# A change to a kernel

A Trainium2 kernel in Tile. Each change is traced through the code before it is run; then its result is given, and at the end why.

## The inputs

From the reference program:

~~~python
D_MODEL = 1024
BATCH = 1
SEQ = 512
DEPTH = 2
DEC_BATCH = 1
DEC_SEQ = 32
PAST_LEN = 512
CHUNK = 64
N_EVEN = (DEPTH + 1) // 2
N_ODD = DEPTH // 2
MIX_WIDTH = D_MODEL
SB_WIDTH = MIX_WIDTH // 2
SB_HEAD_DIM = 64
N_SB_HEADS = SB_WIDTH // SB_HEAD_DIM
SB_SCALE = SB_HEAD_DIM ** -0.5
Q_BLOCK = 128
D_RNN = MIX_WIDTH // 2
N_LRU_BLOCKS = 8
LRU_BLOCK = D_RNN // N_LRU_BLOCKS
CONV_W = 4
LRU_C = 8.0
IN_WIDTH = 3 * SB_WIDTH + 2 * D_RNN
POOL_WINDOWS = (2, 4, 8, 16)
N_POOL_GROUPS = len(POOL_WINDOWS)
POOL_GROUP = D_MODEL // N_POOL_GROUPS
POOL_BUF = max(POOL_WINDOWS) - 1
D_FF = -(-8 * D_MODEL // (3 * 256)) * 256
EPS = 1e-6
kernel_name = "stickbreak_rglru_pool_streaming_step"
_drawn_inputs = setup_inputs
def setup_inputs(seed: int = 0) -> dict:
    key = jax.random.key(seed)
    ks = jax.random.split(key, 32)
    def nrm(k, shape, scale=1.0):
        return jax.random.normal(k, shape, jnp.float32) * scale
    a0 = jax.random.uniform(ks[14], (N_EVEN, D_RNN), jnp.float32, minval=0.9, maxval=0.999) ** (1.0 / LRU_C)
    return {
        "x_prompt": nrm(ks[0], (BATCH, SEQ, D_MODEL)),
        "x_sample": nrm(ks[1], (DEC_BATCH, DEC_SEQ, D_MODEL)),
        "cache_sb_k": nrm(ks[2], (N_EVEN, DEC_BATCH, PAST_LEN, N_SB_HEADS, SB_HEAD_DIM)),
        "cache_sb_v": nrm(ks[3], (N_EVEN, DEC_BATCH, PAST_LEN, N_SB_HEADS, SB_HEAD_DIM)),
        "state_lru_h": nrm(ks[4], (N_EVEN, DEC_BATCH, D_RNN), 0.5),
        "state_lru_conv": nrm(ks[5], (N_EVEN, DEC_BATCH, CONV_W - 1, D_RNN)),
        "state_pool": nrm(ks[6], (N_ODD, DEC_BATCH, POOL_BUF, D_MODEL)),
        "hyb_w_in": nrm(ks[7], (N_EVEN, D_MODEL, IN_WIDTH), D_MODEL ** -0.5),
        "hyb_conv_w": nrm(ks[8], (N_EVEN, CONV_W, D_RNN), CONV_W ** -0.5),
        "hyb_conv_b": nrm(ks[9], (N_EVEN, D_RNN), 0.01),
        "hyb_rg_w": nrm(ks[10], (N_EVEN, N_LRU_BLOCKS, LRU_BLOCK, LRU_BLOCK), LRU_BLOCK ** -0.5),
        "hyb_rg_b": nrm(ks[11], (N_EVEN, D_RNN), 0.01),
        "hyb_ig_w": nrm(ks[12], (N_EVEN, N_LRU_BLOCKS, LRU_BLOCK, LRU_BLOCK), LRU_BLOCK ** -0.5),
        "hyb_ig_b": nrm(ks[13], (N_EVEN, D_RNN), 0.01),
        "hyb_lambda": jnp.log(a0) - jnp.log1p(-a0),
        "hyb_w_out": nrm(ks[15], (N_EVEN, MIX_WIDTH, D_MODEL), MIX_WIDTH ** -0.5),
        "pool_w": nrm(ks[16], (N_ODD, N_POOL_GROUPS, POOL_GROUP, POOL_GROUP), POOL_GROUP ** -0.5),
        "pool_scale": 1.0 + nrm(ks[17], (N_ODD, D_MODEL), 0.1),
        "norm_mix": 1.0 + nrm(ks[18], (DEPTH, D_MODEL), 0.1),
        "norm_ffn": 1.0 + nrm(ks[19], (DEPTH, D_MODEL), 0.1),
        "ffn_gate": nrm(ks[20], (DEPTH, D_MODEL, D_FF), D_MODEL ** -0.5),
        "ffn_up": nrm(ks[21], (DEPTH, D_MODEL, D_FF), D_MODEL ** -0.5),
        "ffn_down": nrm(ks[22], (DEPTH, D_FF, D_MODEL), D_FF ** -0.5),
        "norm_final": 1.0 + nrm(ks[23], (D_MODEL,), 0.1),
    }
def setup_inputs(seed=0):
    import zlib
    import numpy as np
    out = dict(_drawn_inputs(seed))
    spreads = {}
    factors = {'hyb_rg_b': 8.0, 'hyb_ig_b': 8.0}
    for name, (base, spread) in spreads.items():
        noise = np.random.default_rng([zlib.crc32(name.encode()), seed]).standard_normal(out[name].shape)
        drawn = base * np.exp(spread * noise) if base else spread * noise
        out[name] = __import__('jax').numpy.asarray(drawn.astype(out[name].dtype))
    for name, factor in factors.items():
        out[name] = (out[name] * factor).astype(out[name].dtype)
    return out
~~~

## The kernel

This version passes the check below. Parts that the changes do not touch are left out, as marked.

~~~python
import math
from contextlib import ExitStack
import concourse.bass as bass
import concourse.tile as tile
from concourse import mybir
from concourse.masks import make_identity
from concourse._compat import with_exitstack
F32 = mybir.dt.float32
F32R = mybir.dt.float32r
AF = mybir.ActivationFunctionType
ALU = mybir.AluOpType
P = 128
NS, NP = 32, 512
T = NS + NP
HN = T // 2
HALVES = ((0, slice(0, HN)), (1, slice(HN, T)))
LAST = (slice(0, NS + 256), slice(NS + 256, T))
D = 1024
KD = D // P
NH, DH = 8, 64
DR = 512
DFF = 2816
EPS = 1e-6
LT = 547
WINDOWS = (2, 4, 8, 16)
# ... lines 26 to 33 left out
):
    nc = tc.nc
    ve, ac, gp, pe = nc.vector, nc.scalar, nc.gpsimd, nc.tensor
    cst = ctx.enter_context(tc.tile_pool(name="cst", bufs=1))
    big = ctx.enter_context(tc.tile_pool(name="big", bufs=1))
    s2 = ctx.enter_context(tc.tile_pool(name="s2", bufs=2))
    psm = ctx.enter_context(tc.tile_pool(name="psm", bufs=2, space=bass.MemoryType.PSUM))
    pguard = tc.tile_pool(name="pacc", bufs=2, space=bass.MemoryType.PSUM, reuse_waits="tile")
    pacc = pguard.__enter__()
    def opened(name, side, bufs=1):
        guard = tc.tile_pool(name=name, bufs=bufs, side=side, reuse_waits="tile")
        return guard, guard.__enter__()
    lg, lp = opened("lp", "left")
    sl = ctx.enter_context(tc.tile_pool(name="sl", bufs=1, side="right"))
# ... lines 48 to 50 left out
    def nm(s):
        uid[0] += 1
        return f"{s}_{uid[0]}"
    def accp():
        return pacc.tile([P, 2, 512], F32, tag="acc", name=nm("acc"))
    def small(t="sm"):
        return psm.tile([P, 512], F32, tag=t, name=nm(t))
    turn = {"sA": 0, "sB": 0}
    def scr(t):
        i = turn[t] % 3 + 3 * (t == "sB")
        turn[t] += 1
        return sl.tile([P, 1024], F32, tag=f"w{i}", name=nm(t))
    rr = lambda ap: ap.bitcast(F32R)
    def half(ap):
        return ap.rearrange("p (a b) -> p a b", a=2)
    nosync = mybir.DependencyInfo(mybir.DependencyClass.NoSync, mybir.DependencyReason.DATA)
    phases = [[], []]
    def phase(table):
        ins = ac.preload_act_table_set(table).ins
        for p in phases[1]:
            tc.add_manual_dep(ins, p.name, nosync, reason="table")
        phases[0], phases[1] = [ins], []
    def act(*a, **k):
        i = ac.activation(*a, **k).ins
        for p in phases[0]:
            tc.add_manual_dep(i, p.name, nosync, reason="table")
        phases[1].append(i)
# ... lines 78 to 85 left out
    gvec = cst.tile([KD, P], F32, name="gvec")
    ac.dma_start(gvec, norm_mix[0].rearrange("(k p) -> k p", p=P))
    ident = cst.tile([P, P], F32, name="ident")
    make_identity(nc, ident)
    ones = cst.tile([P, P], F32, name="ones")
    gp.memset(ones, 1.0)
    eps = cst.tile([P, 1], F32, name="eps")
    gp.memset(eps, EPS)
    vec = cst.tile([96, P], F32, name="vec")
# ... lines 95 to 109 left out
    m01 = cst.tile([P, NS], F32, name="m01")
# ... lines 111 to 114 left out
    mone = cst.tile([P, NS], F32, name="mone")
    gp.tensor_scalar(mone, m01, -1.0, 1.0, op0=ALU.mult, op1=ALU.add)
    cols0 = cst.tile([P, KD], F32, name="cols0")
# ... lines 118 to 120 left out
    cols = cst.tile([P, 96], F32, name="cols")
    col = lambda i: cols[:, i : i + 1] if i >= KD else cols0[:, i : i + 1]
    def load_w(src, nk):
        raw = wp.tile([P, 8, P], F32, tag="raw", name=nm("raw"))
        nc.sync.dma_start(raw[:, :nk], src.rearrange("(k p) m -> p k m", p=P))
        hi = wp.tile([P, 8, P], F32R, tag="whi", name=nm("whi"))
        ac.activation(hi[:, :nk], raw[:, :nk], AF.Copy)
        lo = wp.tile([P, 8, P], F32R, tag="wlo", name=nm("wlo"))
        ve.tensor_tensor(lo[:, :nk], raw[:, :nk], hi[:, :nk].bitcast(F32), op=ALU.subtract)
        return hi, lo
    def mm3(ps, w, wi, xh, xl, first, last, parts):
        wh, wl = w
        seq = [(wh, xh), (wh, xl), (wl, xh)]
        for j, (a, b) in enumerate(seq):
            for h, s in parts:
                pe.matmul(ps[:, h, : s.stop - s.start], lhsT=a[:, wi, :], rhs=b[:, s],
                          start=first and j == 0, stop=last and j == 2)
    def gemm_steps(ps, src, xh, xl, order=None, parts=HALVES):
        n = src.shape[0] // P
        step = 8 if n == 8 else n // 2
        w = [None]
        def one(pos, j, i):
            if j == 0:
                w[0] = load_w(src[pos * P : (pos + step) * P, :], step)
            mm3(ps, w[0], i, xh[pos + i], xl[pos + i], pos + j == 0, pos + j == n - 1, parts)
        return [lambda a=(pos, j, i): one(*a)
                for pos in range(0, n, step) for j, i in enumerate(order or range(step))]
    def gemm(*a, **k):
        for f in gemm_steps(*a, **k):
            f()
    x = big.tile([P, KD, T], F32, name="x")
    def finish_rs(ss, parts):
        rt = s2.tile([P, 8], F32, tag="rt", name=nm("rt"), bufs=1)
        for r, c0, c1 in parts:
            act(rt[r, c0:c1], ss[r, c0:c1], AF.Sqrt, bias=eps[r], scale=1.0 / D)
            ve.reciprocal(rt[r, c0:c1], rt[r, c0:c1])
        return rt
    def spread(r, rt, ts):
        pb = small(), small()
        for t, s in enumerate(ts):
            n = s.stop - s.start
            o = pb[0][:, P * t : P * t + n] if t < 4 else pb[1][:, :n]
            pe.transpose(o, rt[:n, t : t + 1].to_broadcast([n, P]), ident[:n, :n])
        ac.activation(r[:, ts[0].start : ts[3].stop], pb[0], AF.Copy)
        ac.activation(r[:, ts[4]], pb[1][:, : ts[4].stop - ts[4].start], AF.Copy)
    class Norm:
        def __init__(self, gcol):
            self.gcol = gcol
            self.xh, self.xl = [], []
            self.acc = s2.tile([P, T + NS], F32, tag="nacc", name=nm("nacc"), bufs=1)[:, :T]
        def square(self, k):
            if k == 0:
                ac.activation(self.acc, x[:, k], AF.Square)
            else:
                t = s2.tile([P, T + NS], F32, tag="nsq", name=nm("nsq"), bufs=1)[:, :T]
                ac.activation(t, x[:, k], AF.Square)
                ve.tensor_add(self.acc, self.acc, t)
        def tiles(self, k):
            return [lp.tile([P, T], F32R, tag=f"x{p}{k}", name=nm("x" + p)) for p in "hl"]
        def split(self, k, f=None):
            g = col(self.gcol + k)
            h, l = self.tiles(k)
            (f or ac.activation)(h, x[:, k], AF.Copy, scale=g)
            ve.scalar_tensor_tensor(l, x[:, k], g, h.bitcast(F32), op0=ALU.mult, op1=ALU.subtract)
            self.xh.append(h)
            self.xl.append(l)
        def add(self, k):
            self.split(k)
            self.square(k)
        def rs_tok(self, parts):
            phase("sqrt_and_others")
            pr = small()
            sl = []
            for r0, c, a in parts:
                o = (slice(r0, r0 + a.shape[1]), c, c + 1)
                pe.matmul(pr[o[0], c : c + 1], lhsT=a, rhs=ones[:, 0:1], start=True, stop=True)
                sl.append(o)
            return finish_rs(pr, [(slice(0, P), 0, 4)] + sl[4:])
        def rs(self):
            r = self.r = s2.tile([P, T], F32, tag="rs", name=nm("rs"), bufs=1)
            ts = [slice(P * t, min(T, P * (t + 1))) for t in range(5)]
            rt = self.rs_tok([(0, t, self.acc[:, s]) for t, s in enumerate(ts)])
            return lambda: spread(r, rt, ts)
    class Norm2(Norm):
        def tiles(self, k):
            b = fb(k, "xs")
            return rr(b[:, :T]), rr(b[:, T:])
    class Forms(Norm):
        names = ("b11", "n1", "n2", "b21", "t3", "t4", "b22")
        def __init__(self, gcol, t0):
            super().__init__(gcol)
            self.f, self.d, self.t0 = {}, {}, t0
        def tmp(self, i):
            b = hp.tile([P, T], F32, tag=f"h{'hl'[i % 2]}{self.t0 + i // 2}", name=nm("tmp"))
            return b[:, :HN], b[:, HN:]
        def form(self, n):
            if n not in self.f:
                i = 2 * self.names.index(n)
                if i == 12:
                    b = fb(12, n)
                    b = b[:, :1088], b[:, 1088:]
                else:
                    b = fb(i, n), fb(i + 1, n)
                self.f[n] = [rr(t).rearrange("p (k c) -> p k c", k=4) for t in b]
            return self.f[n]
        def put(self, n, j, src, scale=None):
            h, l = [t[:, j] for t in self.form(n)]
            if scale is None:
                ac.activation(h, src, AF.Copy)
                ve.tensor_tensor(l, src, h.bitcast(F32), op=ALU.subtract)
            else:
                ac.activation(h, src, AF.Copy, scale=scale)
                ve.scalar_tensor_tensor(l, src, scale, h.bitcast(F32), op0=ALU.mult, op1=ALU.subtract)
# ... lines 234 to 239 left out
                d = self.d[j]
                self.put("b11", j, x0, g)
                ve.tensor_tensor(d, x0, x1, op=ALU.subtract)
                self.put("n1", j, d, g)
            else:
                d, g0 = self.d[j], col(self.gcol + j)
                (t, q), (r, _) = self.tmp(2 + 2 * (j % 3)), self.tmp(3 + 2 * (j % 3))
                ac.activation(t, x1, AF.Copy, scale=g)
                ve.scalar_tensor_tensor(q, d, g0, t, op0=ALU.mult, op1=ALU.add)
                self.put("n2", j, q, -1.0)
                self.put("b21", j, x0, g)
                ve.scalar_tensor_tensor(r, x[:, j, HN:], g0, t, op0=ALU.mult, op1=ALU.subtract)
                self.put("t3", j, r, -1.0)
                ve.scalar_tensor_tensor(q, x0, g, q, op0=ALU.mult, op1=ALU.subtract)
                self.put("t4", j, q, -1.0)
                self.put("b22", j, t)
            self.square(k)
    class LateForms(Forms):
        def block(self, k, h):
            j = k % 4
            if k >= 4 or not h:
                return [t[:, j] for t in self.form("b21" if k >= 4 and not h else "b22" if h else "b11")]
            if ("b12", j - j % 2) not in self.f:
                self.f["b12", j - j % 2] = [rr(t) for t in self.tmp2(4 + j // 2)]
            return [t[:, HN * (j % 2) : HN * (j % 2 + 1)] for t in self.f["b12", j - j % 2]]
        def tmp2(self, i):
            return [hp.tile([P, T], F32R if i > 3 else F32, tag=f"h{p}{i}", name=nm("tmp")) for p in "hl"]
        def add(self, k, at):
            gk, (j, i) = col(self.gcol + k), (k % 4, k % 4 // 2)
            bs = [(x[:, k, s], *self.block(k, h)) for h, s in HALVES]
            for src, h, _ in bs:
                ac.activation(h, src, AF.Copy, scale=gk)
            sq = self.acc if k == 0 else hp.tile([P, T], F32, tag=f"h{'hl'[k % 2]}0", name=nm("nsq"))
            ac.activation(sq, x[:, k], AF.Square)
            def low():
                for src, h, l in bs:
                    ve.scalar_tensor_tensor(l, src, gk, h.bitcast(F32), op0=ALU.mult, op1=ALU.subtract)
                if k:
                    ve.tensor_add(self.acc, self.acc, sq)
            if k == 0:
                two = lambda t: t.rearrange("p (j c) -> p j c", j=2)
                self.d, self.t, self.q = [[two(b) for b in self.tmp2(n)] for n in (2, 3, 1)]
            d, t = self.d[i][:, j % 2], self.t[i][:, j % 2]
            at(1, low)
            if k < 4:
                h, l = [b[:, j] for b in self.form("n1")]
                at(1, lambda: ve.tensor_tensor(d, x[:, k, :HN], x[:, k, HN:], op=ALU.subtract))
                at(2, lambda: ac.activation(h, d, AF.Copy, scale=gk))
                at(3, lambda: ve.scalar_tensor_tensor(l, d, gk, h.bitcast(F32), op0=ALU.mult, op1=ALU.subtract))
            else:
                at(1, lambda: ac.activation(t, x[:, k, HN:], AF.Copy, scale=gk))
        def sum(self, n, i, at):
            g = lambda k: col(self.gcol + k)
            d, t, q = [b[i] for b in (self.d, self.t, self.q)]
            o = d if n == "t3" else q
            h, l = [b[:, 2 * i : 2 * i + 2] for b in self.form(n)]
            def value():
                for j in range(2):
                    k = 2 * i + j
                    if n == "n2":
                        ve.scalar_tensor_tensor(q[:, j], d[:, j], g(k), t[:, j], op0=ALU.mult, op1=ALU.add)
                    elif n == "t3":
                        ve.scalar_tensor_tensor(d[:, j], x[:, k, HN:], g(k), t[:, j], op0=ALU.mult, op1=ALU.subtract)
                    else:
                        ve.scalar_tensor_tensor(q[:, j], x[:, 4 + k, :HN], g(4 + k), q[:, j], op0=ALU.mult, op1=ALU.subtract)
            at(0, value)
            at(1, lambda: ac.activation(h, o, AF.Copy, scale=-1.0))
            at(2, lambda: ve.scalar_tensor_tensor(l, o, -1.0, h.bitcast(F32), op0=ALU.mult, op1=ALU.subtract))
    warm = accp()
    for i in range(6):
        pe.matmul(warm[:, 0, :P], lhsT=ones, rhs=ones, start=True, stop=True)
    n0 = Norm(0)
    for t in range(4):
        for h in range(2):
            px = small(("sm", "z")[h])
            for k in range(4):
                pe.transpose(px[:, P * k : P * (k + 1)], xin[t][:, P * (4 * h + k) : P * (4 * h + k + 1)], ident)
            ve.tensor_copy(x[:, 4 * h : 4 * h + 4, NS + P * t : NS + P * (t + 1)], px.rearrange("p (k s) -> p k s", k=4))
    pxs = small()
    for k in range(KD):
        pe.transpose(pxs[:, NS * k : NS * (k + 1)], xsin[:NS, P * k : P * (k + 1)], ident[:NS, :NS])
    ve.tensor_copy(x[:, :, 0:NS], pxs[:, : NS * KD].rearrange("p (k s) -> p k s", k=KD))
    for k in range(KD):
# ... lines 323 to 327 left out
    ss = cst.tile([P, 8], F32, name="ss")
# ... lines 329 to 333 left out
    rs = s2.tile([P, T], F32, tag="rs", name="rs0", bufs=1)
    spread(rs, rt, [slice(NS + P * t, NS + P * (t + 1)) for t in range(4)] + [slice(0, NS)])
    rsv = half(rs)
    kcs = [lp.tile([P, 512], F32, tag=f"kc{i}", name=nm("kc")) for i in range(2)]
    bdr, bdi = [t.rearrange("p (c o) -> p c o", c=4) for t in kcs]
    for t, src in ((bdr, rg_w), (bdi, ig_w)):
        gp.memset(t, 0.0)
        wv = src[0].rearrange("(c two) i o -> two i c o", two=2)
        gp.dma_start(t[0:64, :, 0:64], wv[0])
        gp.dma_start(t[64:128, :, 64:128], wv[1])
    sp = cst.tile([P, 4], F32, name="sp")
    lq_ = cst.tile([P, 4], F32, name="lq_")
    ly = cst.tile([P, 4], F32, name="ly")
    ly2 = cst.tile([P, 4], F32, name="ly2")
# ... lines 348 to 362 left out
    spm4 = cst.tile([P, 4], F32, name="spm4")
    ve.tensor_scalar(spm4, sp, -4.0, None, op0=ALU.mult)
    sp2 = cst.tile([P, 4], F32, name="sp2")
    ve.tensor_scalar(sp2, sp, 2.0, None, op0=ALU.mult)
    gb = cst.tile([P, 8], F32, name="gb")
    ve.tensor_scalar(gb, cols[:, 68:76], 0.5, None, op0=ALU.mult)
    stt = cst.tile([P, 4, 8], F32, name="stt")
    H, lru = [], []
    for c in range(4):
        ps = accp()
        gemm(ps, W0[:, 1536 + P * c : 1536 + P * (c + 1)], n0.xh, n0.xl)
        U = scr("sA")
# ... lines 375 to 379 left out
        Y = scr("sB")
# ... lines 381 to 386 left out
        tr = hp.tile([P, 548], F32, tag=f"hh{4 + c}", name=nm("tr"))
        ti = hp.tile([P, 548], F32, tag=f"hl{c}", name=nm("ti"))
# ... lines 389 to 394 left out
        a = hp.tile([P, 548], F32, tag=f"hh{c}", name=nm("a"))
# ... lines 396 to 399 left out
    for c in range(4):
# ... lines 401 to 404 left out
        h = hp.tile([P, T], F32, tag=f"hl{4 + c}", name=nm("H"))
# ... lines 406 to 411 left out
    def states_out():
        pst = small()
        for c in range(4):
            pe.transpose(pst[:8, P * c : P * (c + 1)], stt[:, c, :], ident)
        sto = s2.tile([P, 512], F32, tag="wt", name="sto")
        ve.tensor_copy(sto[:8], pst[:8])
        gp.dma_start(h_p[0], sto[0:1])
        gp.dma_start(h_s[0], sto[1:2])
        gp.dma_start(c_p[0, 0], sto[2:5])
        gp.dma_start(c_s[0, 0], sto[5:8])
# ... lines 422 to 425 left out
    vc = [lp.tile([P, 512], F32, tag=f"vc{t}", name=nm("vc")) for t in range(4)]
# ... lines 427 to 429 left out
    def cached_k(p):
        pk = small()
        for t in range(4):
            o = 512 * (t % 2) + P * p
            pe.transpose(pk[:, P * t : P * (t + 1)], kraw[t // 2][:, o : o + P], ident)
        kc = lp.tile([P, 512], F32, tag=f"kc{p}", name=nm("kc"))
        ac.activation(kc, pk, AF.Copy)
        kcT.append(kc)
    mh = [hp.tile([P, T], F32R, tag=f"hh{p}", name=nm("mh")) for p in range(4)]
    ml = [hp.tile([P, T], F32R, tag=f"hl{p}", name=nm("ml")) for p in range(4)]
    vtm = lp.tile([P, 2048], F32, tag="vtm", name="vtm").rearrange("p (t c) -> p t c", t=4)
    vsm = lp.tile([NS, 512], F32, tag="vsm", name="vsm")
    qT, kT = [], []
    def stick(w, f):
        n = w.shape[1]
        r = f[:, ::-1]
        ve.tensor_tensor_scan(r, r, r, 1.0, op0=ALU.mult, op1=ALU.min)
        ve.tensor_mul(w[:, : n - 1], w[:, : n - 1], f[:, 1:n])
    def unit_z(p, i):
        N = P * (i + 1)
# ... lines 450 to 467 left out
    def unit_t(p, i, r):
        N = P * (i + 1)
        pw = small()
        for j in range(i + 1):
            pe.transpose(pw[:, P * j : P * (j + 1)], wts[p, i][:, r * N + P * j : r * N + P * (j + 1)], ident)
        wt = s2.tile([P, 512], F32, tag="wt", name=nm("wt"))
        ac.activation(wt[:, :N], pw[:, :N], AF.Copy)
        wts[p, i, r] = wt
    def unit_o(p, i):
        po = small()
        for r in range(2):
            for j in range(i + 1):
                pe.matmul(po[64 * r : 64 * r + 64, :P], lhsT=vtm[:, j, P * p + 64 * r : P * p + 64 * r + 64],
                          rhs=wts[p, i, r][:, P * j : P * (j + 1)], start=j == 0, stop=j == i)
        d = slice(NS + P * i, NS + P * (i + 1))
        ac.activation(mh[p][:, d], po[:, :P], AF.Copy)
        ve.tensor_tensor(ml[p][:, d], po[:, :P], mh[p][:, d].bitcast(F32), op=ALU.subtract)
    wts = {}
    def k_tok(p):
        pk = small()
        for t in range(4):
            pe.transpose(pk[:, P * t : P * (t + 1)], kT[p][:, NS + P * t : NS + P * (t + 1)], ident)
        ko = big.tile([P, 512], F32, tag="ko", name=nm("ko"))
        ac.activation(ko, pk, AF.Copy)
        nc.sync.dma_start(k_p[0, 0].rearrange("(t p) h d -> p t (h d)", p=P)[:, :, P * p : P * (p + 1)],
                          ko.rearrange("p (t c) -> p t c", t=4))
    def k_smp(p):
        pk = small()
        pe.transpose(pk[:NS, :P], kT[p][:, 0:NS], ident)
        ks = big.tile([P, 512], F32, tag="ko", name=nm("ks"))
        ac.activation(ks[:NS, :P], pk[:NS, :P], AF.Copy)
        nc.sync.dma_start(k_s[0, 0].rearrange("t h d -> t (h d)")[:, P * p : P * (p + 1)], ks[:NS, :P])
    def v_tok(p):
        pk = small()
        for t in range(4):
            pe.transpose(pk[:, P * t : P * (t + 1)], vT[p][:, NS + P * t : NS + P * (t + 1)], ident)
        ac.activation(vtm[:, :, P * p : P * (p + 1)], pk.rearrange("p (t c) -> p t c", t=4), AF.Copy)
    def v_smp(p):
        pk = small()
        pe.transpose(pk[:NS, :P], vT[p][:, 0:NS], ident)
        ac.activation(vsm[:, P * p : P * (p + 1)], pk[:NS, :P], AF.Copy)
    vT = []
    parts = {}
    def split_in(name, p, t):
        i = 4 if name == "q" else 6
        h = hp.tile([P, 512], F32R, tag=f"hh{i}", name=nm(name + "h"))
        l = hp.tile([P, 512], F32R, tag=f"hh{i + 1}", name=nm(name + "l"))
        ac.activation(h, t[:, NS:T], AF.Copy)
        ve.tensor_tensor(l, t[:, NS:T], h.bitcast(F32), op=ALU.subtract)
        parts[name, p] = h, l
    def qkv(p):
        pq, pk, pv = accp, accp, accp
        def q_out(ps):
            q = hp.tile([P, T], F32, tag=f"hh{8 + p}", name=nm("q"))
            ve.scalar_tensor_tensor(half(q[:, :T]), ps[:, :, :HN], DH ** -0.5, rsv, op0=ALU.mult, op1=ALU.mult)
            qT.append(q)
            split_in("q", p, q)
        def k_out(ps):
            k = hp.tile([P, T], F32, tag=f"hl{8 + p}", name=nm("k"))
            ve.tensor_mul(half(k[:, :T]), ps[:, :, :HN], rsv)
            kT.append(k)
            split_in("k", p, k)
        def v_out(ps):
            v = s2.tile([P, T], F32, tag=("nacc", "nsq")[p % 2], name=nm("v"), bufs=1)
            ve.tensor_mul(half(v[:, :T]), ps[:, :, :HN], rsv)
            vT.append(v)
        return [f for j, out in enumerate((q_out, k_out, v_out))
                for f in steps(W0[:, 512 * j + P * p : 512 * j + P * (p + 1)], n0.xh, n0.xl, out)]
    def steps(src, xh, xl, out, **k):
        ps = []
        def first(f):
            ps.append(accp())
            fs.extend(gemm_steps(ps[0], src, xh, xl, **k))
        fs = []
        def go(j):
            if j == 0:
                first(None)
            fs[j]()
            if j == KD - 1:
                out(ps[0])
        return [lambda j=j: go(j) for j in range(KD)]
    def v_out():
        nc.sync.dma_start(v_p[0, 0].rearrange("(t p) h d -> p t (h d)", p=P), vtm)
        nc.sync.dma_start(v_s[0, 0].rearrange("t h d -> t (h d)"), vsm)
    at = big.tile([P, P], F32, tag="at", name="at")
# ... lines 553 to 568 left out
    def sample_t(r, new):
        z = wts["s", r]
        pw = small()
        wt = s2.tile([P, 512], F32, tag="wt", name=nm("wt"))
        if new:
            pe.transpose(pw[:NS, :P], z[:, 512:T], ident)
            ac.activation(wt[:NS, :P], pw[:NS, :P], AF.Copy)
        else:
            for j in range(4):
                pe.transpose(pw[:, P * j : P * (j + 1)], z[:, P * j : P * (j + 1)], ident)
            ac.activation(wt, pw, AF.Copy)
        wts["s", r, new] = wt
    def sample_o(r):
        wt, wn = wts["s", r, 0], wts["s", r, 1]
        po = small()
        pov = po[:, :256]
        hv = lambda ap: ap.rearrange("t (p two d) -> t two p d", two=2, d=64)[:, r]
        for j in range(4):
            pe.matmul(pov, lhsT=wt[:, P * j : P * (j + 1)], rhs=hv(vc[j]), start=j == 0, stop=False)
        pe.matmul(pov, lhsT=wn[:NS, :P], rhs=hv(vsm), start=False, stop=True)
        for p in range(4):
            o = slice(32 * p, 32 * p + 32)
            ve.tensor_copy(at[o, 64 * r : 64 * r + 64], po[o, 64 * p : 64 * p + 64])
    def sample_out():
        pt = small()
        pe.transpose(pt[:, :P], at, ident)
        for p in range(4):
            ac.activation(mh[p][:, 0:NS], pt[:, NS * p : NS * (p + 1)], AF.Copy)
        for p in range(4):
            ve.tensor_tensor(ml[p][:, 0:NS], pt[:, NS * p : NS * (p + 1)], mh[p][:, 0:NS].bitcast(F32), op=ALU.subtract)
    def gate(c):
        def out(ps):
            g = hp.tile([P, T], F32, tag=f"hh{4 + c}", name=nm("G"))
            ve.tensor_mul(half(g), ps[:, :, :HN], rsv)
            t = s2.tile([P, T], F32, tag=("nacc", "nsq")[c % 2], name=nm("gt"), bufs=1)
            ac.activation(t, g, AF.Square, scale=0.044715 ** 0.5)
            ve.scalar_tensor_tensor(t, t, 1.0, g, op0=ALU.add, op1=ALU.mult)
            act(t, t, AF.Tanh, scale=(2.0 / math.pi) ** 0.5)
            ve.scalar_tensor_tensor(t, t, 1.0, g, op0=ALU.add, op1=ALU.mult)
            ve.scalar_tensor_tensor(t, t, 0.5, H[c], op0=ALU.mult, op1=ALU.mult)
            h = hp.tile([P, T], F32R, tag=f"hh{4 + c}", name=nm("mh"))
            l = hp.tile([P, T], F32R, tag=f"hl{4 + c}", name=nm("ml"))
            ac.activation(h, t, AF.Copy)
            ve.tensor_tensor(l, t, h.bitcast(F32), op=ALU.subtract)
            mh.append(h)
            ml.append(l)
        return steps(W0[:, 2048 + P * c : 2048 + P * (c + 1)], n0.xh, n0.xl, out)
    def add_x(ps, m):
        ve.tensor_add(half(x[:, m]), half(x[:, m]), ps[:, :, :HN])
    n1 = []
    def mix_out(m):
        def out(ps):
            add_x(ps, m)
            if m > 1:
                n1[0].add(m)
        return steps(w_out[0][:, P * m : P * (m + 1)], mh, ml, out, order=(4, 5, 6, 0, 1, 2, 7, 3))
# ... lines 625 to 649 left out
    lp2 = ctx.enter_context(tc.tile_pool(name="lp2", bufs=1, side="left", reuse_waits="tile"))
    def fb(i, n):
        return lp2.tile([P, 2176 if i == 12 else 1088], F32, tag=f"fb{i}", name=nm(n))
    spare, held = list(range(6)), {}
    def slot(n, dt=F32):
        i = spare.pop(0)
        t = (sl if i < 6 else sl2).tile([P, 1024], dt, tag=f"w{i}", name=nm(n))
        held[id(t)] = t, i
        return t
    def give(*ts):
        for t in ts:
            spare.append(held.pop(id(t))[1])
    v = lambda ap: ap.rearrange("p (u k m) -> p u k m", u=2, k=4)
    PAIRS = DFF // P // 2
    class Steps:
        def __init__(self):
            self.now, self.todo = 0, []
        def later(self, n, f):
            self.todo.append((self.now + n, f))
        def tick(self, sup=None):
            self.now += 1
            due = [t for t in self.todo if t[0] <= self.now]
            self.todo = [t for t in self.todo if t[0] > self.now]
            for _, f in due:
                f()
            if sup:
                sup.ahead()
        def flush(self):
            while self.todo:
                self.tick()
    beat = Steps()
    class Supply:
        def __init__(self, l, plain=False):
            self.l, self.raw, self.w, self.start = l, {}, {}, None
            self.ops = []
            for fp in range(PAIRS):
                self.base = 22 * fp - (6 if plain else 8) * bool(fp)
                (self.pair if fp or not plain else self.plain)(fp)
            self.base += 22
            self.rows(PAIRS, ((-15, -9), (-14, -8), (-12, -6), (-11, -4)))
            self.ops.sort(key=lambda o: o[0])
        def due(self, fp):
            k = (fp - 1) // 2
            fs = [f for f in (4 * k - 2, 4 * k - 1, 4 * k + 1, 4 * k) if f >= 0]
            return fs if fp else [], (0, 1) if fp == PAIRS else (1 - fp % 2,)
        def rows(self, fp, at):
            fs, hs = self.due(fp)
            for (t0, t1), (f, h) in zip(at, [(f, h) for h in hs for f in fs[::2]]):
                r = ffn_down[self.l][P * (f // 2 * 2) : P * (f // 2 * 2 + 2), 512 * h : 512 * (h + 1)]
                r = r.rearrange("(i p) c -> p i c", p=P)
                self.load(t0, (f // 2, h), lambda t, r=r: nc.sync.dma_start(t.rearrange("p (i c) -> p i c", i=2), r))
                self.split(t1, (f // 2, h), (f // 2, h))
        def row(self, f, h):
            return [t.rearrange("p (i c) -> p i c", i=2)[:, f % 2] for t in self.need((f // 2, h))]
        def op(self, at, cost, f):
            self.ops.append((self.base + at, cost, f))
        def load(self, at, n, f):
            def go():
                self.raw[n] = slot(f"r{n[0]}")
                f(self.raw[n])
            self.op(at, 1, go)
        def split(self, at, n, *drop):
            def go():
                hi, lo, raw = slot(f"h{n[0]}", F32R), slot(f"l{n[0]}", F32R), self.raw[n]
                ac.activation(hi, raw, AF.Copy)
                ve.tensor_tensor(lo, raw, hi.bitcast(F32), op=ALU.subtract)
                self.w[n] = hi, lo
                give(*[self.raw.pop(d) for d in drop])
            self.op(at, 2, go)
        def blocks(self, at, n, *which):
            def go(t):
                for b, (f, kh) in enumerate(which):
                    for u, src in enumerate((ffn_gate, ffn_up)):
                        w = src[self.l][512 * kh : 512 * (kh + 1), P * f : P * (f + 1)].rearrange("(k p) m -> p k m", p=P)
                        if b:
                            gp.dma_start(v(t)[:, u], w, accum_op=ALU.add)
                        else:
                            nc.sync.dma_start(v(t)[:, u], w)
            self.load(at, n, go)
        def add(self, at, n, a, b, *drop):
            def go():
                t = self.raw[n] = slot(f"r{n[0]}")
                ve.tensor_add(t, self.raw[a], self.raw[b])
                give(*[self.raw.pop(d) for d in drop])
            self.op(at, 1, go)
        def pair(self, fp):
            n = lambda s: (s, fp)
            f0, f1 = 2 * fp, 2 * fp + 1
            self.blocks(-19, n("t1"), (f1, 0), (f1, 1))
            self.blocks(-17, n("a11"), (f0, 0))
            self.split(-11, n("a11"))
            self.split(-9, n("t1"))
            self.add(-8, n("t2"), n("t1"), n("a11"), n("t1"), n("a11"))
            self.blocks(-6, n("t3"), (f1, 0), (f0, 0))
            self.rows(fp, ((-4, 2), (-3, 3)))
            self.split(0, n("t2"))
            self.blocks(0, n("a12"), (f0, 1))
            self.blocks(2, n("a22"), (f1, 1))
            self.split(4, n("t3"), n("t3"))
# ... lines 749 to 751 left out
            self.split(10, n("t4"), n("t4"))
        def plain(self, fp):
            for j, (t0, t1) in enumerate(((-20, -12), (-18, -10), (-9, -5), (-8, -4))):
                n = f"a{j // 2 + 1}{j % 2 + 1}", fp
                self.blocks(t0, n, (2 * fp + j // 2, j % 2))
                self.split(t1, n, n)
        def ahead(self):
            if self.start is None:
                self.start = beat.now
            while self.ops and self.ops[0][0] <= beat.now - self.start and len(spare) >= self.ops[0][1]:
                self.ops.pop(0)[2]()
        def need(self, n):
            while n not in self.w:
                self.ops.pop(0)[2]()
            return self.w[n]
        def done(self, n):
            give(*self.w.pop(n))
    supply = Supply(0)
    supply.need(("t1", 0))
    n1.append(Forms(16, 8))
    n1[0].add(0)
# ... lines 773 to 778 left out
    hp = ctx.enter_context(tc.tile_pool(name="hp2", bufs=1, side="right", reuse_waits="tile"))
    sc = ctx.enter_context(tc.tile_pool(name="sc2", bufs=2, side="right", reuse_waits="tile"))
    sl2 = ctx.enter_context(tc.tile_pool(name="sl2", bufs=1, side="right", reuse_waits="tile"))
    spare += range(6, 17)
    pone = ctx.enter_context(tc.tile_pool(name="pone", bufs=4, space=bass.MemoryType.PSUM, reuse_waits="tile"))
    def one(n):
        return pone.tile([P, 512], F32, tag="one", name=nm(n))
    ORDER = (("a11", "b11"), ("t1", "n1"), ("t2", "n2"), ("t3", "t3"), ("a12", "b21"), ("a22", "t4"), ("t4", "b22"))
    def hidden(n, t, f, hid):
        a, b = [hp.tile([P, T], F32R, tag=f"h{p}{f % 6}", name=nm("h" + p)) for p in "hl"]
        def low():
            ve.tensor_tensor(b, t, a.bitcast(F32), op=ALU.subtract)
            hid[f] = a, b
        beat.later(n, lambda: ac.activation(a, t, AF.Copy))
        beat.later(n + 1, low)
    def plain(sup, nin, hid):
        s, out = [sc.tile([P, 2 * T], F32, tag=t, bufs=1, name=nm(t)).rearrange("p (f c) -> p f c", f=2) for t in "su"]
        acc = {}
        def mm(i, us, k, bank=None):
            for u in us:
                n = f"a{i + 1}{k // 4 + 1}", 0
                wh, wl = [v(w)[:, u, k % 4] for w in sup.need(n)]
                for h in range(2):
                    if k == 0:
                        acc[i, u, h] = bank()[:, :HN]
                    bh, bl = nin.block(k, h)
                    for j, (a, b) in enumerate(((wh, bh), (wh, bl), (wl, bh))):
                        pe.matmul(acc[i, u, h], lhsT=a, rhs=b, start=k == 0 and j == 0, stop=k == KD - 1 and j == 2,
                                  skip_group_check=True)
            if k % 4 == 3 and us[-1]:
                sup.done(n)
        def gate_out(i):
            for h, c in HALVES:
                ve.tensor_mul(s[:, i, c], acc[i, 0, h], nin.r[:, c])
            beat.later(1, lambda: act(s[:, i], s[:, i], AF.Silu))
            beat.later(2, lambda: ve.tensor_mul(s[:, i], s[:, i], nin.r))
        def up_out(i):
            for h, c in HALVES:
                ve.tensor_mul(out[:, i, c], acc[i, 1, h], s[:, i, c])
            hidden(1, out[:, i], i, hid)
        return mm, gate_out, up_out
    def strassen(sup, nin, fp, hid):
        st = {}
        def product(i, u):
            if i == 0 and u == 0:
                st["s"], st["u"] = [sc.tile([P, 2 * T], F32, tag=t, bufs=1, name=nm(t)).rearrange("p (f c) -> p f c", f=2) for t in "su"]
            if i == 0:
                st["abc", u] = [sc.tile([P, HN], F32, tag=t, name=nm(t)) for t in "abc"]
            bank = "XZXXYXZ"[i]
            first = i in (0, 1, 4)
            if first:
                st[bank, u] = (small("z") if bank == "Z" else one("xy"))[:, :HN]
            o = st[bank, u]
            a, b = ORDER[i]
# ... lines 833 to 836 left out
            for n, (lt, r) in enumerate(mms):
                pe.matmul(o, lhsT=lt, rhs=r, start=first and n == 0, stop=n == 11, skip_group_check=True)
            if u:
                sup.done((a, fp))
# ... lines 841 to 843 left out
            def gate(j):
                ve.tensor_mul(s[:, j, h1], s[:, j, h1], nin.r[:, h1])
                beat.later(1, lambda: act(s[:, j], s[:, j], AF.Silu))
                beat.later(2 if j else 1, lambda: ve.tensor_mul(s[:, j], s[:, j], nin.r))
            if i == 0:
                ac.activation(pa, o, AF.Copy)
            elif i == 2:
                ac.activation(pb, o, AF.Copy)
            elif i == 3:
                ac.activation(pc, o, AF.Copy)
                Z = st["Z", u]
                beat.later(1, lambda: ve.scalar_tensor_tensor(out[:, 1, h1], Z, -1.0, pc, op0=ALU.mult, op1=ALU.subtract))
            elif i == 4:
                ve.tensor_tensor(out[:, 0, h0], o, pa, op=ALU.add)
                if not u:
                    beat.later(1, lambda: ve.tensor_mul(s[:, 0, h0], s[:, 0, h0], nin.r[:, h0]))
            elif i == 5 and u == 0:
                ve.scalar_tensor_tensor(s[:, 1, h0], o, -1.0, nin.r[:, h0], op0=ALU.mult, op1=ALU.mult)
                gate(1)
            elif i == 5:
                def up():
                    ve.scalar_tensor_tensor(out[:, 1, h0], o, -1.0, s[:, 1, h0], op0=ALU.mult, op1=ALU.mult)
                    ve.tensor_mul(out[:, 1, h1], out[:, 1, h1], s[:, 1, h1])
                beat.later(1, up)
                hidden(2, out[:, 1], 2 * fp + 1, hid)
            elif i == 6 and u == 0:
                ve.tensor_tensor(s[:, 0, h1], o, pb, op=ALU.add)
                gate(0)
            elif i == 6:
                ve.tensor_tensor(out[:, 0, h1], o, pb, op=ALU.add)
                beat.later(1, lambda: ve.tensor_mul(out[:, 0], out[:, 0], s[:, 0]))
                hidden(1, out[:, 0], 2 * fp, hid)
        return [lambda i=i, u=u: product(i, u) for i in range(7) for u in range(2)]
    def ffn(sup, nin, after=None, mid={}, last=None, first=None):
        hid = {} if first is None else first
        def down(fp):
            fs, hs = sup.due(fp)
# ... lines 881 to 897 left out
        def last_down():
            fs, _ = sup.due(PAIRS)
            groups = [(0, 1)] + [(m,) for m in range(2, KD)]
            for ms in groups:
                ps = {(m, h): one("ps")[:, :HN] for m in ms for h in range(2)}
                for i, f in enumerate(fs):
                    for (m, h), o in ps.items():
# ... lines 905 to 914 left out
                for m in ms:
                    beat.later(1, lambda m=m: after(m))
            beat.flush()
            for h in range(2):
                for f in fs[::2]:
                    sup.done((f // 2, h))
        for fp in range(PAIRS):
            if fp or first is None:
                prods, sums = strassen(sup, nin, fp, hid), down(fp)
                for n, f in enumerate(prods):
                    if (fp, n) in mid:
                        mid[fp, n]()
                    f()
                    few = len(sup.due(fp)[0]) < 4
# ... lines 929 to 933 left out
        beat.flush()
        if after:
            last_down()
        return hid
    BW = HN - NS - P
    NL = 512 - P - 3 * BW
    TS = [(NS, P)] + [(NS + P - 15 + BW * t, P) for t in range(3)] + [(T - NL - 15, NL + 15), (0, NS)]
    bm = hp.tile([P, 4 * BW], F32, name="bm").rearrange("p (g c) -> p g c", g=4)
    bf = hp.tile([P, 512], F32, name="bf").rearrange("p (g c) -> p g c", g=4)
    bl = big.tile([P, 512], F32, tag="ko", name="bl")[:, : 4 * (NL + NS)].rearrange("p (g c) -> p g c", g=4)
    def band(o, win, off):
        n = o.shape[1]
        gp.affine_select(o, o, pattern=[[1, n]], compare_op=ALU.is_ge, fill=0.0, base=off, channel_multiplier=-1)
        gp.affine_select(o, o, pattern=[[-1, n]], compare_op=ALU.is_ge, fill=0.0, base=win - 1 - off, channel_multiplier=1)
    eye = big.tile([P, P], F32, name="eye")[:, :BW]
    eyl = cst.tile([P, NL], F32, name="eyl")[: NL + 15]
# ... lines 950 to 977 left out
    def pool_load():
        wb = fb(8, "pw"), fb(9, "pw")
        pw = pool["w"] = [wb[g // 2][:, 512 * (g % 2) : 512 * (g % 2 + 1)] for g in range(4)]
        for g in range(4):
            gp.dma_start(pw[g].rearrange("p (k c) -> p k c", k=2), pool_w[0, g].rearrange("(k p) c -> p k c", p=P))
        pool["hraw"] = s2.tile([P, 512], F32, tag="wt", name="hraw")
        gp.dma_start(pool["hraw"][:120, :P], st_pool[0, 0].rearrange("t (k p) -> (t k) p", p=P))
    hist = big.tile([P, P], F32, tag="at", name="hist")[:, :120].rearrange("p (k t) -> p k t", k=KD)
# ... lines 986 to 1016 left out
    def scales(n):
        n.out = n.rs()
        phase("silu_and_others")
    ET = mybir.EngineType
    queues = {ET.PE, ET.DVE, ET.Activation, ET.SP}
    with tc.manual_schedule(engines=queues):
        ffn(supply, n1[0], after0, {(0, 3): lambda: scales(n1[0]), (0, 7): lambda: n1[0].out(), **{(2 * g + 2, 4): lambda g=g: bands(g) for g in range(4)},
                                    (PAIRS - 1, 7): pool_load,
                                    (PAIRS - 1, 12): lambda: pool_hist(0)}, lambda: [pool_hist(i) for i in (1, 2)])
# ... lines 1026 to 1028 left out
    na30 = cst.tile([P, 30], F32, name="na30")
    pst = cst.tile([P, KD, 30], F32, name="pst")
# ... lines 1031 to 1036 left out
    def pool_in(pi, t, i):
        c, n = TS[t]
        for k in range(4 * i, 4 * i + 4):
            o = pi[:n, 256 * (k // 2 % 2) : 256 * (k // 2 % 2 + 1)]
            hi, lo = pwh[:, 256 * k : 256 * (k + 1)], pwl[k // 2][:, 256 * (k % 2) : 256 * (k % 2 + 1)]
            for j, (l, r) in enumerate(((n2.xh[k], hi), (n2.xl[k], hi), (n2.xh[k], lo))):
                pe.matmul(o, lhsT=l[:, c : c + n], rhs=r, start=k % 2 == 0 and j == 0, stop=k % 2 == 1 and j == 2)
    def pool_mid(pi, t, i, eng):
        n = TS[t][1]
        o = (pts[i] if t == 5 else ptm[t][:, 512 * i : 512 * (i + 1)])[:n]
        if eng:
            ve.tensor_scalar(o, pi[:n], rt[:n, t : t + 1], None, op0=ALU.mult)
        else:
            ac.activation(o, pi[:n], AF.Copy, scale=rt[:n, t : t + 1])
    def pool_state(hf):
        pq = one("pq")
        for k in range(4):
            pe.transpose(pq[:30, P * k : P * (k + 1)], pst[:, 4 * hf + k, :], ident)
        so = s2.tile([P, 512], F32, tag="wt", name=nm("so"))
        ac.activation(so[:30], pq[:30], AF.Copy, scale=rt[:30, 6:7])
        gp.dma_start(pl_s[0, 0][:, 512 * hf : 512 * (hf + 1)], so[0:15])
        gp.dma_start(pl_p[0, 0][:, 512 * hf : 512 * (hf + 1)], so[15:30])
    n3 = LateForms(16 + 8, 0)
    todo = {}
    def after(n, f):
        todo.setdefault(step[0] + n, []).append(f)
    def due():
        step[0] += 1
        for f in todo.pop(step[0], []):
            f()
    step = [0]
    def pool_out(m):
        g, i = m // 2, m // 4
        c = slice(P * m, P * (m + 1))
        ci = slice(P * (m % 4), P * (m % 4 + 1))
        pa, pb = small("z"), small()
        for o, l, r in (
            (pa[:, NS : NS + P], ptm[0][:, c], bf[:, g]),
            (pa[:, NS + P : HN], ptm[1][:, c], bm[:, g]),
            (pb[:, :BW], ptm[2][:, c], bm[:, g]),
            (pb[:, BW : 2 * BW], ptm[3][:, c], bm[:, g]),
            (pa[:, :NS], pts[i][:47, ci], bl[:47, g, NL:]),
            (pb[:, 2 * BW : HN], ptm[4][: NL + 15, c], bl[: NL + 15, g, :NL]),
        ):
            pe.matmul(o, lhsT=l, rhs=r, start=True, stop=True)
        for h, pp in enumerate((pa, pb)):
            xs = x[:, m, h * HN : (h + 1) * HN]
            ve.scalar_tensor_tensor(xs, pp[:, :HN], col(40 + m), xs, op0=ALU.mult, op1=ALU.add)
        due()
        n3.add(m, after)
    with tc.manual_schedule(engines=queues):
        supply = Supply(1, plain=True)
        for _ in range(2):
            supply.ops.pop(0)[2]()
        banks = {}
        def into(t, i):
            banks[t, i] = (small if t == 0 and not i else lambda: small("z") if t < 3 and not i else one("pi"))()
            pool_in(banks[t, i], t, i)
        def mid(*ts):
            for n, (t, i) in enumerate(ts):
                pool_mid(banks[t, i], t, i, n % 2)
        supply.need(("a12", 0))
        for _ in range(2):
            supply.ops.pop(0)[2]()
        for t in range(6):
            into(t, 0)
        rt = n2.rs_tok([(0, j, a2[:, c : c + n]) for j, (c, n) in enumerate(TS)] + [(0, 6, na30)])
        into(0, 1)
        mid(*[(t, 0) for t in range(6)])
        supply.need(("a21", 0))
        into(1, 1)
        into(2, 1)
        mid((0, 1), (1, 1))
        supply.need(("a22", 0))
        for m in range(KD):
            pool_out(m)
            if m < 3:
                into(m + 3, 1)
                mid((m + 2, 1))
                if m:
                    pool_state(m - 1)
            elif m == 3:
                mid((5, 1))
                first = {}
                mm, gate_out, up_out = plain(supply, n3, first)
            else:
                beat.tick(supply)
                mm(0, (0, 1), m - 4, lambda: one("f0"))
        give(*ptm, *ptb)
        n3.sum("n2", 0, lambda n, f: after(n + 1, f))
        n3.sum("n2", 1, lambda n, f: after(n + 3, f))
        for i, n in enumerate(("t3", "t3", "t4", "t4")):
            n3.sum(n, i % 2, lambda n, f, i=i: after((5, 6, 11, 13)[i] + n, f))
        after(6, lambda: gate_out(0))
        after(10, lambda: gate_out(1))
        after(9, lambda: up_out(0))
        for m in range(12):
            if m == 2:
                scales(n3)
            if m == 4:
                n3.out()
            due()
            beat.tick(supply)
            if m < 4:
                mm(0, (0, 1), 4 + m, lambda: one("f0"))
            else:
                for k in range(2 * m - 8, 2 * m - 6):
                    mm(1, (k // 8,), k % 8, small if k > 7 else lambda: small("z"))
        beat.later(1, lambda: up_out(1))
        for n in sorted(todo):
            for f in todo[n]:
                beat.later(n - step[0], f)
    TT = [(slice(0, NS), y_s[0])] + [(slice(NS + P * t, NS + P * (t + 1)), y_p[0][P * t : P * (t + 1)]) for t in range(4)]
    def final(sup, hid):
        fs, _ = sup.due(PAIRS)
        grow = fb(0, "grow")[:, :D]
        gp.dma_start(grow, norm_final.rearrange("(o d) -> o d", o=1).to_broadcast([P, D]))
        fss = cst.tile([P, 16], F32, name="fss")
        fin = {}
        def begin(t):
            s, _ = TT[t]
            n = s.stop - s.start
            if t in (0, 3):
                fin[t] = small(), small()
            else:
                fin[t] = one("fa"), one("fb")
            for m in range(KD):
                pe.matmul(fin[t][m // 4][:n, P * (m % 4) : P * (m % 4 + 1)], lhsT=x[:, m, s], rhs=ident, is_transpose=True,
                          start=m % 4 == 0, stop=False, skip_group_check=True)
        def add(t, fs, stop):
            s, _ = TT[t]
            n = s.stop - s.start
            for h in range(2):
                for i, f in enumerate(fs):
                    (wh, wl), (a, b) = sup.row(f, h), hid[f]
                    for j, (lt, r) in enumerate(((a, wh), (b, wh), (a, wl))):
                        pe.matmul(fin[t][h][:n], lhsT=lt[:, s], rhs=r, start=False,
                                  stop=stop and i == len(fs) - 1 and j == 2, skip_group_check=True)
        def out(t):
            s, dst = TT[t]
            n = s.stop - s.start
            y = slot("y")
            q = fss[:n, 3 * t : 3 * t + 3]
            for h in range(2):
                ac.activation(y[:n, 512 * h : 512 * (h + 1)], fin[t][h][:n], AF.Square, accum_out=q[:, h : h + 1])
            ve.tensor_add(q[:, 2:3], q[:, 0:1], q[:, 1:2])
            act(q[:, 2:3], q[:, 2:3], AF.Sqrt, bias=eps[:n], scale=1.0 / D)
            ve.reciprocal(q[:, 2:3], q[:, 2:3])
            for h in range(2):
                c = slice(512 * h, 512 * (h + 1))
                ve.scalar_tensor_tensor(y[:n, c], fin[t][h][:n], q[:, 2:3], grow[:n, c], op0=ALU.mult, op1=ALU.mult)
                (ac if h else nc.sync).dma_start(dst[:, c], y[:n, c])
            give(y)
# ... lines 1190 to 1200 left out
    with tc.manual_schedule(engines=queues):
        final(supply, ffn(supply, n3, first=first))
_INS = [
    "x_prompt", "x_sample", "cache_sb_k", "cache_sb_v", "state_lru_h", "state_lru_conv", "state_pool",
# ... lines 1205 to 1207 left out
_OUTS = [
# ... lines 1209 to 1214 left out
def kernel(**inputs):
# ... lines 1216 to 1222 left out
    for name in _INS:
        a = _np.ascontiguousarray(inputs[name])
        arrays[f"in_{name}_dram"] = a
        args.append(nc.dram_tensor(f"in_{name}_dram", a.shape, _mybir.dt.from_np(a.dtype), kind="ExternalInput").ap())
    for i, (shape, dtype) in enumerate(_OUTS):
        dt = _mybir.dt.from_np(_np.dtype(dtype))
        args.append(nc.dram_tensor(f"out_{i}_dram", shape, dt, kind="ExternalOutput").ap())
# ... lines 1230 to 1234 left out
~~~

## The check

Each version is built for the chip and then run in the instruction-level simulator with its race detector on. The run must end, and the outputs must be finite and agree with the reference within bounds. A version can fail by a data race, a semaphore race, a deadlock, NaN or inf, wrong values, a read of memory that it has not written, or a refusal by the build. The simulator fills memory that was never written with NaN and refuses most reads of bytes that still belong to an earlier tile. Tile gives a tile its slot at its first write; tiles of one tag take their slots in the order in which the code first writes them, while other ready work may be reordered; a deadlock over slots is found when the kernel is built. The race detector takes semaphore waits and drains, with what follows from them, as order. Queue order serves between TensorE's matmuls and transposes, except in the row-tile case below; on another engine it does not order a compute instruction's write after an earlier compute instruction's read, whatever the distance. It also counts as data races, when nothing orders them, two engines on one PSUM bank and 32-partition quadrant, reads included; two matmuls from different row tiles of one tiling mode into one bank and quadrant; and two Pool instructions in which different Q7 cores both read or both write the same 16 partitions, the cores being counted from each operand's start partition. A wait on an engine's compute instruction covers its earlier compute instructions. Most reads of SBUF or PSUM bytes last written under another tensor's name are refused, padding included.

## Change 1, to the kernel above

~~~diff
--- before.py
+++ after.py
@@ -278,7 +278,7 @@
                     ve.tensor_add(self.acc, self.acc, sq)
             if k == 0:
                 two = lambda t: t.rearrange("p (j c) -> p j c", j=2)
-                self.d, self.t, self.q = [[two(b) for b in self.tmp2(n)] for n in (2, 3, 1)]
+                self.d, self.t, self.q = [[two(b) for b in self.tmp2(n)] for n in (2, 1, 3)]
             d, t = self.d[i][:, j % 2], self.t[i][:, j % 2]
             at(1, low)
             if k < 4:
@@ -1102,7 +1102,7 @@
             into(t, 0)
         rt = n2.rs_tok([(0, j, a2[:, c : c + n]) for j, (c, n) in enumerate(TS)] + [(0, 6, na30)])
         into(0, 1)
-        mid(*[(t, 0) for t in range(6)])
+        mid(*[(t, 0) for t in (3, 4, 0, 1, 2, 5)])
         supply.need(("a21", 0))
         into(1, 1)
         into(2, 1)
@@ -1115,32 +1115,32 @@
                 mid((m + 2, 1))
                 if m:
                     pool_state(m - 1)
-            elif m == 3:
-                mid((5, 1))
-                first = {}
-                mm, gate_out, up_out = plain(supply, n3, first)
             else:
+                if m == 3:
+                    mid((5, 1))
+                    first = {}
+                    mm, gate_out, up_out = plain(supply, n3, first)
                 beat.tick(supply)
-                mm(0, (0, 1), m - 4, lambda: one("f0"))
+                mm(0, (0, 1), m - 3, lambda: one("f0"))
         give(*ptm, *ptb)
         n3.sum("n2", 0, lambda n, f: after(n + 1, f))
         n3.sum("n2", 1, lambda n, f: after(n + 3, f))
         for i, n in enumerate(("t3", "t3", "t4", "t4")):
-            n3.sum(n, i % 2, lambda n, f, i=i: after((5, 6, 11, 13)[i] + n, f))
+            n3.sum(n, i % 2, lambda n, f, i=i: after((5, 6, 10, 12)[i] + n, f))
         after(6, lambda: gate_out(0))
-        after(10, lambda: gate_out(1))
+        after(9, lambda: gate_out(1))
         after(9, lambda: up_out(0))
-        for m in range(12):
+        for m in range(11):
             if m == 2:
                 scales(n3)
             if m == 4:
                 n3.out()
             due()
             beat.tick(supply)
-            if m < 4:
-                mm(0, (0, 1), 4 + m, lambda: one("f0"))
+            if m < 3:
+                mm(0, (0, 1), 5 + m, lambda: one("f0"))
             else:
-                for k in range(2 * m - 8, 2 * m - 6):
+                for k in range(2 * m - 6, 2 * m - 4):
                     mm(1, (k // 8,), k % 8, small if k > 7 else lambda: small("z"))
         beat.later(1, lambda: up_out(1))
         for n in sorted(todo):
~~~

### Trace

**Step 1. The hunks.**
- Hunk 1: in `LateForms.add`, `self.t` moves from `tmp2(3)` to `tmp2(1)` and `self.q` from `tmp2(1)` to `tmp2(3)`. This touches the `hp` tags `hh1`, `hl1`, `hh3`, `hl3`, one slot each.
- Hunk 2: the first `mid` runs over t = 3, 4, 0, 1, 2, 5. This touches the drain order of the PSUM tags `sm`, `z`, `one` and the engine chosen by `n % 2`.
- - Hunk 3a: the first `beat.tick` and `mm(0, ..., 0)` move to m = 3, with k = m - 3.
- Hunk 3b: t4 sums use offsets 10 and 12; `gate_out(1)` uses 9.
- Hunk 3c: the second loop has 11 trips; `mm(0)` takes k = 5 + m for m < 3, and `mm(1)` takes 2m-6 and 2m-5 afterwards.

**Step 2. Hunk 1: who held tag 1, and who takes it next?** `t` is first written at `at(1, lambda: ac.activation(t, x[:, k, HN:], ...))` for k = 4. `add(4)` runs at step 5, so the write falls at step 6. The earlier `hidden` tiles in tags 1 and 3 hold f = 19 and 21, both used up in layer 0, before this block. The next taker of tag 1 is `hidden` with f = 1, from `up_out(1)`, after the loop. The last read of `t` is in the t3 sums at steps 13 and 14, so it is emitted well before.

**Step 3. The new place of `q`.** Tag 3 is next taken by `hidden` with f = 3, in strassen pair fp = 1, through `hidden(2, out[:, 1], 2 * fp + 1, hid)` at i = 5. The last reads of `q` are the low parts of t4, at most three ticks after the loop. Are those emitted before product i = 5, u = 1, the twelfth of the pair? The tick lines in `ffn` are partly left out. The t4 form is itself an operand of product i = 5 (`("a22", "t4")`), so that product needs these reads' results already. `d` stays in tag 2. Shapes are equal, `[P, T]` F32, so space does not grow.

**Step 4. Hunk 2: can a bank wait on a later drain?** The `one` tag has four slots. `into(3..5, 0)` take three, and `into(0, 1)` the fourth. `into(1, 1)` and `into(2, 1)` need (3,0) and (4,0) drained; both drains are now the first two of `mid`, emitted before. The `sm` tag holds (0,0) and `pr`, and `z` holds (1,0) and (2,0); all are drained before `pool_out(0)` takes `z` and `sm`. Engines change to ScalarE for t = 3 and VectorE for t = 4. Both read PSUM and write SBUF, which the Trainium skill's PSUM page permits for those engines. `rt` is written by `rs_tok` above the call. Every `ptm[t]` half is still written once, and t = 5 still writes `pts[0]`.

**Step 5. Hunk 3a: are four `one` banks free at m = 3?** `mm` with k = 0 calls `bank()` for u = 0, 1 and h = 0, 1, which makes four. Earlier takers are `into(m + 3, 1)` for m = 0..2 and `pq` in `pool_state(0)` and `pool_state(1)` at m = 1, 2. The `pq` tiles are read by `ac.activation(so[:30], ...)` in the same call. The last `pi` is (5,1), drained by `mid((5, 1))`, which stands before `mm` in the m = 3 branch. No later `one` is taken until strassen, and `pool_out` uses only `z` and `sm`. TensorE therefore waits only on work already queued elsewhere.

**Step 6. Are the moving operands written in time?** `due()` makes step = m + 1 in trip m. `add(k)` emits the high part at step k + 1 and the low part at step k + 2.
- m = 3, k = 0: low at step 2, now 4.
- m = 5, k = 2: low at step 4, now 6.
- m = 7, k = 4: low at step 6, now 8; `block(4, h)` gives b21 or b22.
- Second loop, m = 0, k = 5: low at step 7, now 9.
- m = 2, k = 7: low at step 9, now 11.
So k = 0..7 is covered once each, start at 0 and stop at 7.

**Step 7. The weights.** `supply.need` has been called for a12, a21 and a22 before the loop, and a11 precedes a12 in the plain schedule. `done(("a11", 0))` falls at k = 3 (m = 6), after its last read; a12 goes at k = 7. In `mm(1)`, `us[-1]` is 0 for u = 0, so a21 and a22 are kept until u = 1. Neither is released early.

**Step 8. Can `slot` pop an empty `spare`?** Ticks were 4 + 12 and are 5 + 11, both 16, and k = 0 is still at tick 1 and `mm(1)` at tick 9. Only `give(*ptm, *ptb)` comes one tick later. `ahead` tests `len(spare) >= self.ops[0][1]`, so it delays and then catches up. Sixteen ticks end the block as before.

**Step 9. Hunk 3b: the sums.** After the first loop step = 8.
- n2: values at 9 and 11; `t` for k = 6, 7 is written at 8 and 9.
- t3: values at 13 and 14, overwriting `d` after n2's reads.
- t4: values at 18 and 20, overwriting `q` after n2's low reads at 11 and 13.
The second loop ends at step 19. Left over are 20, 20, 21, 22, turned into `beat.later` of 1, 1, 2, 3, the same distances as before from the old end at step 20.

**Step 10. Gates.** `n3.out()` at m = 4 precedes `due()` to step 13, so `nin.r` is written before `gate_out(0)` at 14. `mm(0)` ended at step 11. `mm(1)` u = 0 ends at m = 6, step 15, before `gate_out(1)` at 17. `up_out(0)` is also at 17, queued after it. Its `s[:, 0]` was passed through Silu at m = 5 and multiplied at m = 6; `hid[0]` is set at m = 9. `gate_out(1)` finishes at m = 9, and `up_out(1)` runs one tick after the loop.

**Step 11. Hunk 3c: trips and banks.** m = 3 gives 0, 1; m = 6 gives 6, 7; m = 10 gives 14, 15: sixteen in all. `z` is taken twice at m = 3, after `pool_out(7)`. `sm` is taken twice at 8 (m = 7), after `spread`'s two banks of m = 4 were copied out by ScalarE. `pr` at m = 2 is read by the `Sqrt` in the same call. No cycle appears.

**Step 12. Weighing.** No place gives a fault. The riskiest new access is the four-bank take at m = 3, closed by `mid((5, 1))` standing before it; next is `q` in tag 3, whose closing rests partly on unseen tick lines. The forecast is a pass.

Verdict before the run: it passes the check (chance of passing: 90 in 100).

### Result

The version passed the check. It also gave the right result on a Trainium2 chip.

## Why change 1 passed

A near version deadlocked:

~~~text
DeadlockException: Deadlock detected!
Tile grow_1736_12194 (needed by I-12195, InstDMACopy from kernel.py::1153) is waiting for a slot of tag 'fb0' of pool 'lp2' (bufs=1); all of that tag's slots are held by b11_1130_7902.
Tile hl_1214_8420 (needed by I-8465, InstTensorTensor from kernel.py::790) is waiting for a slot of tag 'hl1' of pool 'hp2' (bufs=1); all of that tag's slots are held by tmp_1139_7914.
Tile rt3_1251_8666 (needed by I-8667, InstDMACopy from kernel.py::727) is waiting for a slot of tag 'w8' of pool 'sl2' (bufs=1); all of that tag's slots are held by ht3_1228_8504.
[cut]
~~~

From that version to this one:

~~~diff
--- before.py
+++ after.py
@@ -279,5 +279,5 @@
             if k == 0:
                 two = lambda t: t.rearrange("p (j c) -> p j c", j=2)
-                self.d, self.t, self.q = [[two(b) for b in self.tmp2(n)] for n in (2, 3, 1)]
+                self.d, self.t, self.q = [[two(b) for b in self.tmp2(n)] for n in (2, 1, 3)]
             d, t = self.d[i][:, j % 2], self.t[i][:, j % 2]
             at(1, low)
@@ -1127,5 +1127,5 @@
         n3.sum("n2", 1, lambda n, f: after(n + 3, f))
         for i, n in enumerate(("t3", "t3", "t4", "t4")):
-            n3.sum(n, i % 2, lambda n, f, i=i: after((5, 6, 11, 13)[i] + n, f))
+            n3.sum(n, i % 2, lambda n, f, i=i: after((5, 6, 10, 12)[i] + n, f))
         after(6, lambda: gate_out(0))
         after(9, lambda: gate_out(1))
~~~

The riskiest place is tag `hl1`, which `hidden` with f = 1 takes shortly after the 11-trip loop.

In the near version `q[1]` lay in `hl1`, with t4 offsets 11 and 13. The last sum gave its value at step 21, its high part at 22 and its low part at 23. The loop ends at step 19, so the `beat.later` distances were 2, 3 and 4. `beat.later(1, lambda: up_out(1))` runs at tick 1, and its `hidden(1, ...)` puts `ve.tensor_tensor(b, ...)`, the first write of the new `hl1`, at tick 3. The last read of `q[1]` stood behind it at tick 4, on the same VectorE queue, whose order `tc.manual_schedule` fixes. The write waits for a slot that only the later read frees. The message names this pair: `hl_1214_8420` waits on `hl1`, held by `tmp_1139_7914`. The `fb0` and `w8` waits likely follow from it.

Here `(2, 1, 3)` moves `q` to tag 3, next taken by f = 3 in pair 1. Tag 1 holds `t`, last read at step 14. Offsets 10 and 12 also bring the low part to tick 3, appended ahead of `hidden`'s. By that count either hunk alone would do; not run. In the old kernel the 12th trip ended at step 20, giving the same tick 3.

The rule, from code and message: where both stand on one engine whose order `tc.manual_schedule` fixes, a one-slot tag's last read must precede its next first write in queue order.

The trace in hindsight. The forecast was right. Steps 2, 3 and 9 decided it: the last read of `t` at steps 13 and 14, `q` moved to a tag whose next taker is f = 3, and leftovers at distances 1, 1, 2, 3. These recount correctly, as do the 16 ticks and the `mm` trips. Step 3 leaned on left-out tick lines in `ffn`; its doubt about `q` in tag 3 is settled by the clean build and the correct chip result. The trace did not set `up_out(1)`'s two `hidden` writes beside the last read of `q` in its old tag, so it did not say what fault the tag move and the new t4 offsets keep out.

To carry over. When a loop over a delayed-work queue is shortened, recount, for each one-slot tag, the tick of the old tile's last read against the tick of the next tile's first write, down to the append order within a tick.
